# A change to a kernel

A Trainium2 kernel in Tile. Each change is traced through the code before it is run; then its result is given, and at the end why.

## The inputs

From the reference program:

~~~python
D_MODEL = 1024
BATCH = 1
SEQ = 512
DEPTH = 2
GRID_W = 64
CTX_LEN = 256
HEAD_DIM = 64
N_Q_HEADS = 8
N_KV_HEADS = 2
Q_PER_KV = N_Q_HEADS // N_KV_HEADS
ATTN_WIDTH = N_Q_HEADS * HEAD_DIM
KV_WIDTH = N_KV_HEADS * HEAD_DIM
WINDOW = 128
BLOCK = 128
ROPE_BASE = 10000.0
POOL_WINDOWS = (2, 4, 8, 16)
POOL_GROUP = 64
POOL_WIDTH = POOL_GROUP * len(POOL_WINDOWS)
CONV_WIDTH = 256
CONV_K = 31
N_BRANCH = 3
SPLIT_POOL = POOL_WIDTH
SPLIT_Q = SPLIT_POOL + ATTN_WIDTH
SPLIT_K = SPLIT_Q + KV_WIDTH
SPLIT_V = SPLIT_K + KV_WIDTH
SPLIT_CONV = SPLIT_V + 2 * CONV_WIDTH
IN_WIDTH = SPLIT_CONV + N_BRANCH * D_MODEL
D_FF = 4 * D_MODEL
ALPHA = (2 * DEPTH) ** 0.25
BETA = (8 * DEPTH) ** -0.25
LN_EPS = 1e-5
NEG = -1e30
kernel_name = "hybrid_pool_swa_conformer_deepnorm_dit"
_drawn_inputs = setup_inputs
def setup_inputs(seed: int = 0) -> dict:
    key = jax.random.key(seed)
    ks = jax.random.split(key, 32)
    f = jnp.float32
    D = D_MODEL
    def nrm(k, shape, s):
        return jax.random.normal(k, shape, f) * s
    return {
        "x": nrm(ks[0], (BATCH, SEQ, D), 1.0),
        "c": nrm(ks[1], (BATCH, D), 1.0),
        "ctx": nrm(ks[2], (BATCH, CTX_LEN, D), 1.0),
        "c_ctx": nrm(ks[3], (D,), 1.0),
        "w_mod": nrm(ks[4], (DEPTH, D, 6 * D), 0.5 * D ** -0.5),
        "b_mod": nrm(ks[5], (DEPTH, 6 * D), 0.02),
        "w_in": nrm(ks[6], (DEPTH, D, IN_WIDTH), D ** -0.5),
        "b_in": nrm(ks[7], (DEPTH, IN_WIDTH), 0.02),
        "pool_w": nrm(ks[8], (DEPTH, len(POOL_WINDOWS), POOL_GROUP, POOL_GROUP), POOL_GROUP ** -0.5),
        "pool_scale": 1.0 + nrm(ks[9], (DEPTH, POOL_WIDTH), 0.02),
        "w_pool_out": nrm(ks[10], (DEPTH, POOL_WIDTH, D), POOL_WIDTH ** -0.5),
        "attn_sink": nrm(ks[11], (DEPTH, N_Q_HEADS), 0.5),
        "w_attn_out": nrm(ks[12], (DEPTH, ATTN_WIDTH, D), ATTN_WIDTH ** -0.5),
        "conv_w": nrm(ks[13], (DEPTH, CONV_K, CONV_WIDTH), CONV_K ** -0.5),
        "conv_b": nrm(ks[14], (DEPTH, CONV_WIDTH), 0.02),
        "conv_ln_g": 1.0 + nrm(ks[15], (DEPTH, CONV_WIDTH), 0.02),
        "conv_ln_b": nrm(ks[16], (DEPTH, CONV_WIDTH), 0.02),
        "w_conv_out": nrm(ks[17], (DEPTH, CONV_WIDTH, D), CONV_WIDTH ** -0.5),
        "w_out": nrm(ks[18], (DEPTH, D, D), BETA * D ** -0.5),
        "ln1_g": 1.0 + nrm(ks[19], (DEPTH, D), 0.02),
        "ln1_b": nrm(ks[20], (DEPTH, D), 0.02),
        "w_mlp1": nrm(ks[21], (DEPTH, D, D_FF), D ** -0.5),
        "b_mlp1": nrm(ks[22], (DEPTH, D_FF), 0.02),
        "w_mlp2": nrm(ks[23], (DEPTH, D_FF, D), BETA * D_FF ** -0.5),
        "b_mlp2": nrm(ks[24], (DEPTH, D), 0.02),
        "ln2_g": 1.0 + nrm(ks[25], (DEPTH, D), 0.02),
        "ln2_b": nrm(ks[26], (DEPTH, D), 0.02),
    }
def setup_inputs(seed=0):
    import zlib
    import numpy as np
    out = dict(_drawn_inputs(seed))
    spreads = {}
    factors = {'ctx': 8.0,
     'c_ctx': 4.197,
     'b_mod': 3.352,
     'b_in': 8.0,
     'pool_scale': 8.0,
     'attn_sink': 8.0,
     'w_attn_out': 2.76,
     'conv_b': 8.0,
     'conv_ln_g': 8.0,
     'conv_ln_b': 8.0,
     'b_mlp1': 8.0,
     'b_mlp2': 8.0}
    for name, (base, spread) in spreads.items():
        noise = np.random.default_rng([zlib.crc32(name.encode()), seed]).standard_normal(out[name].shape)
        drawn = base * np.exp(spread * noise) if base else spread * noise
        out[name] = __import__('jax').numpy.asarray(drawn.astype(out[name].dtype))
    for name, factor in factors.items():
        out[name] = (out[name] * factor).astype(out[name].dtype)
    return out
~~~

## The kernel

This version passes the check below. Parts that the changes do not touch are left out, as marked.

~~~python
import heapq
from contextlib import ExitStack
import numpy as np
import concourse.bass as bass
import concourse.tile as tile
from concourse import mybir
from concourse._compat import with_exitstack
F32 = mybir.dt.float32
F32R = mybir.dt.float32r
AF = mybir.ActivationFunctionType
ALU = mybir.AluOpType
AX = mybir.AxisListType
PSUM = bass.MemoryType.PSUM
DRAM = bass.MemoryType.DRAM
P = 128
D = 1024
KD = D // P
TL, TC = 512, 256
TA = TL + TC
DEPTH = 2
NH, NKV, HD = 8, 2, 64
SCALE = HD ** -0.5
ALPHA = (2 * DEPTH) ** 0.25
EPS = 1e-5
NEG = -1e30
CK = 31
HALO = CK // 2
PADP = 8
RW = TL + 2 * PADP
RB = 5
NIN = 36
NF = 32
GRP = 4
NGRP = NF // GRP
NRING = 7
W_S = 3500
W_S3 = 12000
W_PT = 5000
W_CN = 10000
W_PV = 1800
NEXTRA = (4, 6)
W_CHAIN = ((51000, 33000, 45000, 45000, 45000, 45000),
           (30000, 42000, 30000, 30000),
           (35000, 35000, 35000, 35000, 80000, 60000))
ON_I0 = "G"
ON_I1 = "GV"
W_MOD = 13000
NST = 3
XTB = 6
WMB = 10
E_A = 100
E_B = 30
W_PP = 2800
W_PC = 0
MODV = (0, 2)
POST = 3
TAIL = 0
TAIL3 = 3
ON_L = "GV"
ON_C = "G"
MODVC = ()
W_VAL = 9000
EV_MOD = 3500
W_CONV0 = 145000
W_CONV1 = 118000
T_POOL, T_Q, T_K, T_V, T_A, T_B, T_G = 0, 2, 6, 7, 8, 10, 12
T_PRE = (T_A, T_B, T_A + 1, T_B + 1, T_POOL)
POOL_W = (2, 4, 8, 16)
SHUF = [(i + 16) % 32 for i in range(32)]
@with_exitstack
def backbone(ctx: ExitStack, tc: tile.TileContext, I: dict, out: bass.AP):
    nc = tc.nc
    V, S, G, T = nc.vector, nc.scalar, nc.gpsimd, nc.tensor
    cst = ctx.enter_context(tc.tile_pool(name="cst", bufs=1))
    ab = ctx.enter_context(tc.tile_pool(name="ab", bufs=1))
    dram = ctx.enter_context(tc.tile_pool(name="dram", bufs=1, space=DRAM))
    psa = ctx.enter_context(tc.tile_pool(name="psa", bufs=2, space=PSUM))
    cnt = {"n": 0}
    def uid(s):
        cnt["n"] += 1
        return f"{s}_{cnt['n']}"
    def bank(pool=None):
        return (pool or psa).tile([P, 512], F32, tag="ps", name=uid("ps"))
    def load(pool, ap, tag, **kw):
        t = pool.tile(list(ap.shape), F32, tag=tag, name=uid(tag), **kw)
        nc.sync.dma_start(out=t, in_=ap)
        return t
    ident = load(cst, I["ident"], "ident")
    idr = cst.tile([P, P], F32R, tag="idr", name="idr")
    V.tensor_copy(idr, ident)
    mhalf = cst.tile([P, 8], F32, tag="mhalf", name="mhalf")
    V.memset(mhalf, -0.5)
    unit = cst.tile([P, 2, 32], F32, tag="unit", name="unit")
# ... lines 94 to 96 left out
    sc = cst.tile([P, KD, 32], F32, tag="sc", name="sc")
    AB = [
        [ab.tile([P, KD, TA], F32R, tag=f"{n}{h}", name=f"act{n}{h}") for h in "hl"]
        for n in "ab"
    ]
    wp = ctx.enter_context(tc.tile_pool(name="wp", bufs=NRING))
    ring = {"n": 0, "lo": 0, "extra": None, "size": NRING, "on": "GGV", "early": 0}
    def raw():
        return wp.tile([P, 512], F32, tag="raw", name=uid("raw"), bufs=5)
    def weight_unit(ap):
        with tc.high_priority(ring["early"]):
            return weight_parts(ap)
    def weight_parts(ap):
        r = raw()
        nc.sync.dma_start(out=r, in_=ap)
        pool = wp if ring["n"] % ring["size"] < NRING else ring["extra"]
        ring["n"] += 1
        wh = pool.tile([P, 512], F32R, tag="wh", name=uid("wh"))
        wl = pool.tile([P, 512], F32R, tag="wl", name=uid("wl"))
        S.copy(wh, r)
        ring["lo"] += 1
        e = V if ring["on"][ring["lo"] % len(ring["on"])] == "V" else G
        e.tensor_tensor(out=wl, in0=r, in1=wh[:].bitcast(F32), op=ALU.subtract)
        return wh, wl
    def weight_a(ap):
        u = [weight_unit(ap[:, c:c + 512]) for c in range(0, ap.shape[1], 512)]
        def at(hl, k):
            return u[k // 4][hl][:, (k % 4) * P:(k % 4 + 1) * P]
        return at
    def mm_a_steps(w, x, ks, outs, w0=0, start=True, stop=True):
        for ps, sl in outs:
            for n, k in enumerate(ks):
                first, last = n == 0, n == len(ks) - 1
                for hl, xi in ((0, 0), (0, 1), (1, 0)):
                    T.matmul(ps, w(hl, w0 + n), x[xi][:, k, sl],
                             start=(start and first and hl == 0 and xi == 0),
                             stop=(stop and last and hl == 1))
                yield 3 * (sl.stop - sl.start)
    def mm_b_steps(ps, x, k0, n, tsl, w, cs=slice(0, 512)):
        for k in range(n):
            wh, wl = w[k][0][:, cs], w[k][1][:, cs]
            T.matmul(ps, x[0][:, k0 + k, tsl], wh, start=(k == 0), stop=False)
            T.matmul(ps, x[0][:, k0 + k, tsl], wl, start=False, stop=False)
            T.matmul(ps, x[1][:, k0 + k, tsl], wh, start=False, stop=(k == n - 1))
            yield 3 * (cs.stop - cs.start)
    modT = {}
    grow = {}
    def mod_steps(i, s, c0, n, chunk, psum=None, ps=None, row=None):
        q = n // 4
        ps = bank(psum) if ps is None else ps
        for k in range(KD):
            for j in range(4):
                if j == 0 or (j * q) % w.shape[-1] == 0:
                    w = chunk()
                    c = c0 + j * q
                    nc.sync.dma_start(out=w, in_=I["wmod"][i, s, k, :, c:c + w.shape[-1]])
                o = (j * q) % w.shape[-1]
                T.matmul(ps[32 * j:32 * j + 32, :q], sc[:, k, :], w[:, o:o + q],
                         start=(k == 0), stop=(k == KD - 1))
                if w.shape[-1] == q and j < 3:
                    yield
            yield
        mod_finish(i, s, c0, n, ps, row)
        yield
    def mod_sums_steps(i, s, chunk, psum):
        rows = 2 if i == 0 or s < 2 else 1
        acc = [chunk() for _ in range(rows)]
        for k in range(KD):
            w = chunk()
            nc.sync.dma_start(out=w, in_=I["wmod"][i, s, k])
            for r in range(rows):
                for h in range(2):
                    o, x = (t[:, h * 512:(h + 1) * 512] for t in (acc[r], w))
                    if k == 0:
                        V.tensor_scalar(out=o, in0=x, scalar1=sc[:, k, r:r + 1], scalar2=None, op0=ALU.mult)
                    else:
                        V.scalar_tensor_tensor(out=o, in0=x, scalar=sc[:, k, r:r + 1], in1=o,
                                               op0=ALU.mult, op1=ALU.add)
            yield
        ps = bank(psum)
        for r in range(rows):
            for j in range(4):
                T.matmul(ps[32 * j:32 * j + 32, :256], unit[:, r, :], acc[r][:, j * 256:(j + 1) * 256],
                         start=(r == 0), stop=(r == rows - 1))
        yield
        mod_finish(i, s, 0, D, ps, None)
        yield
    def mod_finish(i, s, c0, n, ps, row):
        q = n // 4
        if row is None:
            row = cst.tile([P, 256], F32, tag="row", name=uid("row"))
            nc.sync.dma_start(out=row, in_=I["bmod"][i, s])
        V.tensor_add(row, ps[:, :q], row)
        if s in (2, 5):
            V.tensor_scalar(out=row, in0=row, scalar1=(0.5 if s == 2 else 1.0) / ALPHA, scalar2=None,
                            op0=ALU.mult)
            d = dram.tile([2, D], F32, tag=f"g{i}{s}", name=uid("gd"))
            for j in range(4):
                nc.sync.dma_start(out=d[:, j * q:(j + 1) * q], in_=row[32 * j:32 * j + 2, :])
            grow[i, s] = d
        else:
# ... lines 198 to 200 left out
            if (i, s) not in modT:
                modT[i, s] = cst.tile([P, 2, KD], F32, tag=f"mT{i % 2}{s}", name=uid("mT"))
# ... lines 203 to 208 left out
    LS, CS = slice(0, TL), slice(TL, TA)
    def split(hi, lo, src, eh, el):
        if eh is S:
            S.copy(hi, src)
        else:
            eh.tensor_copy(hi, src)
        el.tensor_tensor(out=lo, in0=src, in1=hi.bitcast(F32), op=ALU.subtract)
    def stats(pool, n):
        return pool.tile([P, n, 6], F32, tag=f"st{n}", name=uid("st"), bufs=8 if n < 4 else 1)
    def ln_finish(pool, st, eps=EPS):
        mv = pool.tile([P, 2], F32, tag="mv", name=uid("mv"), bufs=6)
        V.bn_aggr(mv, st)
        rs = pool.tile([P, 3], F32, tag="rs", name=uid("rs"), bufs=6)
        V.tensor_scalar(out=rs[:, 0:1], in0=mv[:, 1:2], scalar1=eps, scalar2=None, op0=ALU.add)
        G.tensor_tensor(out=rs[:, 1:2], in0=rs[:, 0:1], in1=mhalf[:, 0:1], op=ALU.pow)
        V.scalar_tensor_tensor(out=rs[:, 2:3], in0=mv[:, 0:1], scalar=-1.0, in1=rs[:, 1:2],
                               op0=ALU.mult, op1=ALU.mult)
        return mv[:, 0:1], rs[:, 1:2], rs[:, 2:3]
    def ln_stats(pool, xt):
        st = stats(pool, 2)
        for h in range(2):
            V.bn_stats(st[:, h, :], xt[:, h * 512:(h + 1) * 512])
        return ln_finish(pool, st)
    def normalise(h, xt, nt, ln):
        mu, rs, nmr = ln
        if h == 0:
            V.tensor_scalar(out=nt, in0=xt, scalar1=mu, scalar2=rs, op0=ALU.subtract, op1=ALU.mult)
        else:
            S.activation(nt, xt, AF.Identity, bias=nmr, scale=rs)
    def modulate(pool, h, nt, i, s, st, dst, tt, onv):
        sh, scl = modT[i, s][:, st, :], modT[i, s + 1][:, st, :]
        ps = bank()
        for k in range(4):
            T.transpose(ps[:, k * P:(k + 1) * P], nt[:, k * P:(k + 1) * P], ident)
        hf = pool.tile([P, 4, P], F32, tag="hf", name=uid("hf"), bufs=2)
        for k in range(4):
# ... lines 245 to 249 left out
            else:
                S.activation(hf[:, k, :], src, AF.Identity, bias=sh[:, kk:kk + 1],
                             scale=scl[:, kk:kk + 1])
        sl = (slice(None), slice(4 * h, 4 * h + 4), slice(tt * P, (tt + 1) * P))
        split(dst[0][sl], dst[1][sl], hf[:, :, :], S, G)
    def glu(pool, scratch, j, ps_a, ps_b, b_in, st):
        n = TL if st == 0 else TC
        sg = scratch("sgb")
        S.activation(sg[:, :n], ps_b, AF.Sigmoid, bias=b_in[:, T_B + j:T_B + j + 1])
        gl = pool.tile([P, n + 2 * HALO], F32, tag=f"gl{st}", name=uid("gl"), bufs=2)
        G.memset(gl[:, 0:HALO], 0.0)
        G.memset(gl[:, HALO + n:], 0.0)
        mid = gl[:, HALO:HALO + n]
        S.activation(mid, ps_a, AF.Identity, bias=b_in[:, T_A + j:T_A + j + 1])
        G.tensor_tensor(out=mid, in0=mid, in1=sg[:, :n], op=ALU.mult)
        return gl
    def conv(pool, psum, cvec, gls, st):
        n = TL if st == 0 else TC
        ps = psum.tile([P, 1024], F32, tag="S", name=uid("cp"))
        accs = []
        for j in range(2):
            gl, run = gls[j, st], ps[:, j * 512:j * 512 + n]
            acc = pool.tile([P, n], F32, tag=f"ca{st}", name=uid("ca"), bufs=2)
            V.tensor_scalar(out=run, in0=gl[:, 0:n], scalar1=cvec[:, j, 0:1], scalar2=cvec[:, j, 31:32],
                            op0=ALU.mult, op1=ALU.add)
            for k in range(1, CK):
                V.scalar_tensor_tensor(out=run if k < CK - 1 else acc, in0=gl[:, k:k + n],
                                       scalar=cvec[:, j, k:k + 1], in1=run, op0=ALU.mult, op1=ALU.add)
            accs.append(acc)
        return accs
    def conv_norm(pool, scratch, cvec, accs, st, dst):
        n = TL if st == 0 else TC
        base = 0 if st == 0 else TL
        for b0 in range(0, n, 256):
            pt, pb = bank(), bank()
            for q in range(2):
                for j in range(2):
# ... lines 287 to 289 left out
            for q in range(2):
                x = pt[:, q * 256:(q + 1) * 256]
                sb = stats(pool, 1)
                V.bn_stats(sb[:, 0, :], x)
                mu, rs, _ = ln_finish(pool, sb)
                V.tensor_scalar(out=nt[:, q * 256:(q + 1) * 256], in0=x, scalar1=mu, scalar2=rs,
                                op0=ALU.subtract, op1=ALU.mult)
# ... lines 297 to 301 left out
            for j in range(2):
                g, b = cvec[:, j, 32:33], cvec[:, j, 33:34]
                y = scratch("cy")[:, :256]
                V.tensor_scalar(out=y, in0=pb[:, j * 256:(j + 1) * 256], scalar1=g, scalar2=b,
                                op0=ALU.mult, op1=ALU.add)
                sg = scratch("cs")[:, :256]
                S.activation(sg, y, AF.Sigmoid)
                V.tensor_mul(y, y, sg)
                sl = (slice(None), 2 + j, slice(base + b0, base + b0 + 256))
                split(dst[0][sl], dst[1][sl], y[:, :], V, G)
            yield 2000
    def pool_branch(scratch, j, ps, b_in, inv, st, dst):
# ... lines 314 to 339 left out
        for h in range(2):
            lvl = 2 * j + 1 + h
            r = slice(64 * h, 64 * h + 64)
            t = s[lvl]
            V.scalar_tensor_tensor(out=d[r, :], in0=t[r, PADP:PADP + n], scalar=1.0 / (1 << lvl),
# ... lines 345 to 348 left out
        sl = (slice(None), 4 + j, slice(base, base + n))
        split(dst[0][sl], dst[1][sl], d[:, :], V, G)
    def rope(sh, qf, cs):
        V.stream_shuffle(out=sh, in_=qf[:, LS], mask=SHUF)
        G.tensor_tensor(out=sh, in0=sh, in1=cs[:, 1, :], op=ALU.mult)
        V.tensor_mul(qf[:, LS], qf[:, LS], cs[:, 0, :])
        V.tensor_add(qf[:, LS], qf[:, LS], sh)
    def softmax_pv(pp, pss, g, Pt, vtiles, negm, sums, V_, sink, dst, qsl):
        es = pp.tile([P, 4], F32, tag="es", name=uid("es"), bufs=2)
# ... lines 358 to 368 left out
        def transposes(ns):
            big = pss.tile([P, 1024], F32, tag="S", name=uid("pt"))
            for n in ns:
                pt = big[:, (n % 2) * 512:(n % 2 + 1) * 512]
                for a in range(4):
                    T.transpose(pt[:, a * P:(a + 1) * P], Pt[a][:, n * P:(n + 1) * P], ident)
                pts.append(pt)
# ... lines 376 to 378 left out
        for n0 in range(0, nt, 2):
# ... lines 380 to 382 left out
            for n in ns:
                ph = pp.tile([P, 512], F32R, tag="pth", name=uid("pth"), bufs=2)
                pl = pp.tile([P, 512], F32R, tag="ptl", name=uid("ptl"), bufs=2)
# ... lines 386 to 394 left out
        t1 = pp.tile([P, 512], F32R, tag="pth", name=uid("pth"), bufs=2)[0:64, :].bitcast(F32)
        t1 = t1.rearrange("p (a q) -> p a q", a=4)
        S.copy(t1, po[64:128, :].rearrange("p (a q) -> p a q", a=4))
        ot = pp.tile([P, 2, P], F32, tag="ot", name=uid("ot"), bufs=1)
# ... lines 399 to 401 left out
        sl = (slice(None), slice(4 + 2 * g, 6 + 2 * g), qsl)
        split(dst[0][sl], dst[1][sl], ot[:, :, :], V, G)
    def attn_ctx(pp, pss, g, nb, Q, KH, KL, V_, nsink, sink, dst):
        qsl = slice(TL + nb * P, TL + (nb + 1) * P)
        s = pss.tile([P, 1024], F32, tag="S", name=uid("S"))
# ... lines 407 to 410 left out
        negm = pp.tile([P, 4], F32, tag="ngm", name=uid("ngm"), bufs=3)
        mx = pp.tile([P, 4], F32, tag="mx", name=uid("mx"), bufs=3)
        V.tensor_reduce(out=mx, in_=s.rearrange("p (a k) -> p a k", a=4), axis=AX.X, op=ALU.max)
        V.scalar_tensor_tensor(out=negm, in0=mx, scalar=-SCALE, in1=nsink[:, 4 * g:4 * g + 4],
                               op0=ALU.mult, op1=ALU.min)
        sums = pp.tile([P, 4], F32, tag="sums", name=uid("sums"), bufs=3)
        Pt = []
        for a in range(4):
            p = pp.tile([P, 640], F32, tag="P", name=uid("P"), bufs=8)
# ... lines 420 to 424 left out
    def attn_lat(pp, pss, g, n, Q, KH, KL, V_, nsink, sink, dst, masks):
# ... lines 426 to 430 left out
        negm = pp.tile([P, 4], F32, tag="ngm", name=uid("ngm"), bufs=3)
        mx = pp.tile([P, 4], F32, tag="mx", name=uid("mx"), bufs=3)
        sums = pp.tile([P, 4], F32, tag="sums", name=uid("sums"), bufs=3)
        Pt = []
        for a in range(4):
            s = pss.tile([P, 1024], F32, tag="S", name=uid("S"))
# ... lines 437 to 451 left out
            p = pp.tile([P, 640], F32, tag="P", name=uid("P"), bufs=8)
# ... lines 453 to 460 left out
    def tick(cols):
        pe["t"] += cols
        while pe["due"] and pe["due"][0][0] <= pe["t"]:
            drain(heapq.heappop(pe["due"])[2])
        if pe["pace"] is not None and pe["t"] >= pe["next"]:
            pe["next"] = pe["t"] + pe["every"]
            next(pe["pace"], None)
    def drain(steps):
        for cols in steps:
            tick(cols)
    def later(cols, steps):
        pe["n"] += 1
        heapq.heappush(pe["due"], (pe["t"] + cols, pe["n"], steps))
    def flush():
        while pe["due"]:
            drain(heapq.heappop(pe["due"])[2])
    def ready(left):
        while len(pe["due"]) > left:
            drain(heapq.heappop(pe["due"])[2])
    def pace(steps, every, start=0):
        pe["pace"], pe["every"], pe["next"] = steps, every, pe["t"] + start
    consts = {}
    def fetch(i):
        consts[i] = [load(cst, I[n] if n == "inv" else I[n][i], n)
                     for n in ("b_in", "cvec", "inv", "psc", "sink")]
    def w_phase(i, A, B, has_ctx, pre, todo):
        outs_all = [(0, LS), (1, CS)] if has_ctx else [(0, LS)]
        LC = [sl for _, sl in outs_all]
        W = TA if has_ctx else TL
        with ExitStack() as ph:
            sm = ph.enter_context(tc.tile_pool(name=f"smW{i}", bufs=1, reuse_waits="tile"))
# ... lines 492 to 494 left out
            nsink = sm.tile([P, NH], F32, tag="nsink", name=uid("nsink"))
            V.tensor_scalar(out=nsink, in0=sink, scalar1=-1.0, scalar2=None, op0=ALU.mult)
            bg = sm.tile([P, 3 * KD], F32, tag="bg", name=uid("bg"))
            V.tensor_scalar(out=bg, in0=b_in[:, T_G:], scalar1=0.5, scalar2=None, op0=ALU.mult)
            mg = ph.enter_context(tc.tile_pool(name=f"mg{i}", bufs=4 if todo else 6, reuse_waits="tile"))
            sgd = [dram.tile([P, W], F32, tag=f"sg{i}{m}", name=uid("sgd")) for m in range(KD)]
            mfd = [dram.tile([P, W], F32, tag=f"mf{i}{m}", name=uid("mfd")) for m in range(KD)]
            mix = ph.enter_context(ExitStack())
            kv = mix.enter_context(tc.tile_pool(name=f"kv{i}", bufs=1, reuse_waits="tile"))
            t12 = mix.enter_context(ExitStack())
            cp = t12.enter_context(tc.tile_pool(name=f"cp{i}", bufs=1, side="right", reuse_waits="tile"))
            def scratch(name):
                return cp.tile([P, RW], F32, tag="t", name=uid(name), bufs=RB)
# ... lines 508 to 512 left out
            psg = ph.enter_context(tc.tile_pool(name=f"psg{i}", bufs=2, space=PSUM, reuse_waits="tile"))
            pss = mix.enter_context(tc.tile_pool(name=f"pss{i}", bufs=2, space=PSUM, reuse_waits="tile"))
            if todo:
                pace((x for s in todo[:1] for x in mod_steps(i, s, 0, D, lambda: mg.tile(
                    [P, W], F32, tag="sg", name=uid("wm"))[:, :512])), 10000, 20000)
            def proj(t, sls):
                w = weight_a(I["win"][i, t])
                o = [(bank(psg)[:, :sl.stop - sl.start], sl) for sl in sls]
                drain(mm_a_steps(w, A, range(KD), o))
                return [x[0] for x in o]
            pend = []
            def gate_steps(m, b, w2=None, ks=(), done=None):
                t = KD * b + m
                w = weight_a(I["win"][i, T_G + t])
                g = mg.tile([P, W], F32, tag="sg", name=uid("sg"))
# ... lines 528 to 536 left out
                return g
            def piece(w, ks, w0, g, o, done):
                while ks[0] not in mixed:
                    yield None
                yield from branch_steps(w, ks, w0, g, [o], psg)
                if done:
                    done(g)
            def branch_steps(w, ks, w0, g, outs, pool):
                for _, sl in outs:
                    ps = bank(pool)[:, :sl.stop - sl.start]
                    yield from mm_a_steps(w, B, ks, [(ps, sl)], w0)
                    V.scalar_tensor_tensor(out=g[:, sl], in0=g[:, sl], scalar=1.0, in1=ps,
                                           op0=ALU.add, op1=ALU.mult)
# ... lines 550 to 554 left out
                def merge(m, e):
                    G.tensor_tensor(out=d[m], in0=d[m], in1=e, op=ALU.add)
                    nc.sync.dma_start(out=mfd[m], in_=d.pop(m))
# ... lines 558 to 565 left out
            def weight_half(m):
                w = weight_unit(I["wbr"][i, m][:, 0:4 * P])
                return lambda hl, k: w[hl][:, k * P:(k + 1) * P]
            mixed = set()
            other = gated_steps()
            def cover(cols):
                while cols > 0:
                    c = next(other, None)
                    if c is None:
                        return
                    tick(c)
                    cols -= c
            cs = load(kv, I["cs"], "cs")
            masks = kv.tile([P, 2, P], F32R, tag="masks", name=uid("masks"))
            KH = [kv.tile([P, TA], F32R, tag=f"kh{g}", name=uid("kh")) for g in range(NKV)]
            KL = [kv.tile([P, TA], F32R, tag=f"kl{g}", name=uid("kl")) for g in range(NKV)]
            V_ = kv.tile([P, 6, NKV, P], F32R, tag="V", name=uid("V"))
            def evac(ps, t):
                qf = kv.tile([P, TA], F32, tag="qf", name=uid("qf"))
                for st, p_ in enumerate(ps):
                    sl = (LS, CS)[st]
                    S.activation(qf[:, sl], p_, AF.Identity, bias=b_in[:, t:t + 1])
                return qf
            def query(Q, g, jj, temp):
                t = T_Q + 2 * g + jj
                qf = evac(proj(t, LC), t)
                rope(temp, qf, cs)
                for par in range(2):
                    r = slice(64 * par, 64 * par + 64)
                    ro = slice(64 - 64 * par, 128 - 64 * par)
                    q = Q[2 * jj + par]
                    S.copy(q[r, :W], qf[r, :W])
                    V.tensor_tensor(out=q[ro, :W], in0=qf[r, :W], in1=q[r, :W].bitcast(F32),
                                    op=ALU.subtract)
# ... lines 600 to 610 left out
            def values():
                pt = pss.tile([P, 1024], F32, tag="S", name=uid("vt"))
                for t in range(6):
                    T.transpose(pt[:, t * P:(t + 1) * P], vf[:, t * P:(t + 1) * P], ident)
                src = pt[:, :6 * P].rearrange("p (t g d) -> p t g d", t=6, g=NKV)
                for g in range(NKV):
                    for t in (slice(0, 4), slice(4, 6)):
                        vh, vl = (V_[:, t, g, c:c + 64] for c in (0, 64))
                        S.copy(vh, src[:, t, g, :])
                        V.tensor_tensor(out=vl, in0=src[:, t, g, :], in1=vh.bitcast(F32), op=ALU.subtract)
                yield 0
# ... lines 622 to 631 left out
            Q = [kv.tile([P, W], F32R, tag=f"q{a}", name=uid("q")) for a in range(4)]
# ... lines 633 to 637 left out
            def pool_products():
                for j in range(2):
                    pw = scratch("pw")[:, :P]
                    nc.sync.dma_start(out=pw, in_=I["poolw"][i, j])
                    pwh = cp.tile([P, P], F32R, tag="pwh", name=uid("pwh"))
                    pwl = cp.tile([P, P], F32R, tag="pwl", name=uid("pwl"))
# ... lines 644 to 668 left out
            pp = mix.enter_context(tc.tile_pool(name=f"pp{i}", bufs=1, side="right", reuse_waits="tile"))
            if todo:
                for _ in pe["pace"]:
                    pass
                pace((x for s in todo[1:] for x in mod_steps(i, s, 0, D, lambda: pp.tile(
                    [P, 256], F32, tag="wm", name=uid("wm"), bufs=3))), EV_MOD)
            def items():
                for g in range(NKV):
                    if g:
                        Q[:] = [kv.tile([P, W], F32R, tag=f"q{a}", name=uid("q")) for a in range(4)]
                        for jj in range(2):
                            query(Q, g, jj, pp.tile([P, TL], F32, tag="rt", name=uid("rt"), bufs=1))
                    for n in range(4):
                        yield attn_lat(pp, pss, g, n, Q, KH, KL, V_, nsink, sink, B, masks)
                        if has_ctx and n % 2:
                            yield attn_ctx(pp, pss, g, n // 2, Q, KH, KL, V_, nsink, sink, B)
            queue, flight = items(), {"n": 0, "scores": False, "busy": False, "products": None, "held": []}
            def launch():
                while flight["n"] < 2 and not flight["scores"] and not flight["busy"]:
                    flight["busy"] = True
                    x = next(queue, None)
                    flight["busy"] = False
                    if x is None:
                        return
                    flight["n"] += 1
                    flight["scores"] = True
                    later(0, block_steps(x))
            def block_steps(x):
                r = next(x, 0)
                if r is None:
                    flight["scores"] = False
                    later(0, block_steps(x))
                    launch()
# ... lines 702 to 707 left out
                elif r[0] == "products":
                    if flight["products"]:
                        flight["held"].append(resume(x))
                    else:
                        yield from resume(x)
# ... lines 713 to 715 left out
            def resume(x):
                flight["products"] = x
                yield from block_steps(x)
            launch()
            while pe["due"]:
                c = next(other, None)
                if c is None:
                    drain(heapq.heappop(pe["due"])[2])
                else:
                    tick(c)
# ... lines 726 to 730 left out
            pace(None, 0)
            ring["on"] = "GV"
            fin = ph.enter_context(tc.tile_pool(name=f"fin{i}", bufs=3, reuse_waits="tile"))
            drain(other)
            for m in range(KD):
                w = weight_a(I["wbr"][i, m][:, 4 * P:8 * P])
                g = fin.tile([P, W], F32, tag="g", name=uid("fg"))
                nc.sync.dma_start(out=g, in_=sgd[m])
                d = fin.tile([P, W], F32, tag="d", name=uid("fd"))
                nc.sync.dma_start(out=d, in_=mfd[m])
                drain(branch_steps(w, (4, 5, 6, 7), 0, g, outs_all, psg))
                V.tensor_add(d, d, g)
                split(A[0][:, m, :W], A[1][:, m, :W], d[:, :], S, G)
# ... lines 744 to 746 left out
            pace(None, 0)
    xres = {}
    def m_phase(i, A, B, has_ctx, last, todo):
        NT = 6 if has_ctx else 4
        ph = ExitStack()
        psp = ExitStack()
        wx = ph.enter_context(tc.tile_pool(name=f"wx{i}", bufs=NEXTRA[not has_ctx], reuse_waits="tile"))
        sm = ph.enter_context(tc.tile_pool(name=f"smM{i}", bufs=1, reuse_waits="tile"))
        bcp = ph.enter_context(tc.tile_pool(name=f"bc{i}", bufs=4, side="right", reuse_waits="tile"))
        psb = psp.enter_context(tc.tile_pool(name=f"psbM{i}", bufs=5, space=PSUM, reuse_waits="tile"))
        psm = psp.enter_context(tc.tile_pool(name=f"psmM{i}", bufs=1, space=PSUM, reuse_waits="tile"))
        ring.update(extra=wx, size=NRING + NEXTRA[not has_ctx], n=0)
        ws = [weight_unit(I["wout"][i, 0, k]) for k in range(KD)]
        b1 = load(sm, I["b1"][i], "b1")
        def bcast(ap, name):
            t = bcp.tile([P, D], F32, tag="bc", name=uid(name))
            nc.sync.dma_start(out=t, in_=ap.partition_broadcast(P))
            return t
        def rows(tag):
            return [sm.tile([P, D], F32, tag="R", name=uid(tag), bufs=NT) for _ in range(NT)]
        def temp(name):
            return sm.tile([P, 512], F32, tag="t5", name=uid(name), bufs=4)
        def half(src, h):
            t = temp("xh")
            nc.sync.dma_start(out=t, in_=src[:, h * 512:(h + 1) * 512])
            return t
        def post(y, st, lng, lnb, mode=POST):
            mu, rs, nmr = ln_finish(sm, st, EPS / ALPHA ** 2)
            for h in range(2):
                yh, hs = y[:, h * 512:h * 512 + 512], slice(h * 512, h * 512 + 512)
                if (mode >> h) & 1:
                    V.scalar_tensor_tensor(out=yh, in0=yh, scalar=mu, in1=lng[:, hs],
                                           op0=ALU.subtract, op1=ALU.mult)
                    V.scalar_tensor_tensor(out=yh, in0=yh, scalar=rs, in1=lnb[:, hs],
                                           op0=ALU.mult, op1=ALU.add)
                else:
                    S.activation(yh, yh, AF.Identity, bias=nmr, scale=rs)
                    V.tensor_mul(yh, yh, lng[:, hs])
                    G.tensor_tensor(out=yh, in0=yh, in1=lnb[:, hs], op=ALU.add)
        def norm_mod(y, li, s, tt, wait):
            ln = ln_stats(sm, y)
            for h in range(2):
                yh = y[:, h * 512:(h + 1) * 512]
                normalise(1, yh, yh, ln)
            p0 = tc.cur_priority
            def transposes():
                for h in range(2):
                    with tc.high_priority(tc.cur_priority - p0):
                        modulate(sm, h, y[:, h * 512:(h + 1) * 512], li, s, tt // 4, B, tt,
                                 MODVC if s == 0 else MODV)
                    yield 1024
            later(wait, transposes())
        gb = [bcast(grow[i, 2][st], "g1") for st in range(2 if has_ctx else 1)]
        lng, lnb = bcast(I["ln1_g"][i], "lng"), bcast(I["ln1_b"][i], "lnb")
        R = rows("R")
        sts = [stats(sm, 2) for _ in range(NT)]
        x1d = [dram.tile([P, D], F32, tag=f"x1_{i}_{tt}", name=uid("x1d")) for tt in range(NT)]
        passes = [(0, range(2)), (1, range(4)), (0, range(2, 4))]
        if has_ctx:
            passes = [(0, range(2)), (1, range(4)), (0, range(2, NT)), (1, range(4, NT))]
        seen = set()
        for h, tts in passes:
            if seen:
                ring["early"] = E_A
                ws = [weight_unit(I["wout"][i, h, k]) for k in range(KD)]
                ring["early"] = 0
            hs = slice(h * 512, (h + 1) * 512)
            for tt in tts:
                xh = half(xres[tt], h)
                ps = bank(psb)
                drain(mm_b_steps(ps, A, 0, KD, slice(tt * P, (tt + 1) * P), ws))
                V.tensor_mul(ps, ps, gb[tt // 4][:, hs])
                V.tensor_add(R[tt][:, hs], ps, xh)
                V.bn_stats(sts[tt][:, h, :], R[tt][:, hs])
                if tt in seen:
                    post(R[tt], sts[tt], lng, lnb)
                    nc.sync.dma_start(out=x1d[tt], in_=R[tt])
                    norm_mod(R[tt], i, 3, tt, W_CHAIN[0 if has_ctx else 1][tt])
                seen.add(tt)
        acc = None
        streams = [LS] + ([CS] if has_ctx else [])
        def hidden(ps, sl, ft, k):
            n = sl.stop - sl.start
            r = temp("hr")[:, :n]
            S.activation(r, ps, AF.Relu, bias=b1[:, ft:ft + 1])
            S.activation(r, r, AF.Square)
            split(A[0][:, k, sl], A[1][:, k, sl], r, V, V)
        def mlp1(ft, sls, w=None):
            w = w or weight_a(I["w1"][i, ft])
            for sl in sls:
                ps = bank(psb)[:, :sl.stop - sl.start]
                drain(mm_a_steps(w, B, range(KD), [(ps, sl)]))
                hidden(ps, sl, ft, ft % (2 * GRP))
        def mlp2(g, ws, tts, hs=(0, 1), outer=False):
            order = [(h, tt) for tt in tts for h in hs] if outer else [(h, tt) for h in hs for tt in tts]
            for h, tt in order:
                if (g, h) not in ws:
                    ws[g, h] = [weight_unit(I["w2"][i, g, h, k]) for k in range(GRP)]
                parts = [slice(0, 512)]
                if last and done.get((tt, h)) == NGRP - 1 and tt == NT - 1:
                    parts = [slice(0, 256), slice(256, 512)]
                pss = []
                for cs in parts:
                    pss.append(bank(psb)[:, cs])
                    drain(mm_b_steps(pss[-1], A, (g * GRP) % (2 * GRP), GRP, slice(tt * P, (tt + 1) * P),
                                     ws[g, h], cs))
                ps = pss[0]
                hs_ = slice(h * 512, (h + 1) * 512)
                a = acc[tt][:, hs_]
                done[tt, h] = done.get((tt, h), 0) + 1
                if done[tt, h] < NGRP:
                    V.tensor_add(a, ps, a)
                    if done[tt, h] == NGRP - 1:
                        V.tensor_mul(a, a, gb[tt // 4][:, hs_])
                        G.tensor_tensor(out=a, in0=a, in1=half(x1d[tt], h), op=ALU.add)
                    continue
                for cs, ps in zip(parts, pss):
                    V.tensor_mul(ps, ps, gb[tt // 4][:, hs_][:, cs])
                    V.tensor_add(a[:, cs], ps, a[:, cs])
                st = sts[tt]
                m = st.shape[1] // 2
                for n in range(m):
                    V.bn_stats(st[:, h * m + n, :], a[:, n * 512 // m:(n + 1) * 512 // m])
                if done[tt, 1 - h] < NGRP:
                    continue
                post(acc[tt], sts[tt], lng, lnb, POST if not last else TAIL3 if tt == NT - 1 else TAIL)
                if last:
                    for q in range(2):
                        qs = slice(q * 512, q * 512 + 512)
                        nc.sync.dma_start(out=out[tt * P:(tt + 1) * P, qs], in_=acc[tt][:, qs])
                    continue
                if tt < 4:
                    xres[tt] = dram.tile([P, D], F32, tag=f"x2_{i}_{tt}", name=uid("x2d"))
                    nc.sync.dma_start(out=xres[tt], in_=acc[tt])
                norm_mod(acc[tt], i + 1, 0, tt, W_CHAIN[2][tt])
        done = {}
        w = [weight_a(I["w1"][i, f]) for f in range(GRP)]
        acc = rows("acc")
        for t in acc:
            nc.sync.dma_start(out=t, in_=I["b2"][i].partition_broadcast(P))
        w2s = {}
        for n, sl in enumerate([slice(0, 256), slice(256, 512)] + ([CS] if has_ctx else [])):
            ready(2 if n == 0 or (n == 1 and has_ctx) else 0)
            for f in range(len(w)):
                mlp1(f, [sl], w[f])
            if n == 0 and not has_ctx:
                mlp2(0, w2s, range(2), (0,))
            if n == 1 and has_ctx:
                w.append(weight_a(I["w1"][i, GRP]))
                mlp1(GRP, [LS], w[GRP])
        ring["on"] = "GGV"
        if todo:
            pace((x for a in todo for x in mod_sums_steps(*a, lambda: bcp.tile(
                [P, D], F32, tag="bc", name=uid("wm")), psm)), W_MOD)
        for g in range(NGRP):
            if len(w) <= (g + 1) * GRP < NF:
                mlp1((g + 1) * GRP, streams)
            if g == NGRP - 2:
                if todo:
                    for _ in pe["pace"]:
                        pass
                pace(None, 0)
                gb = [bcast(grow[i, 5][st], "g2") for st in range(2 if has_ctx else 1)]
                lng, lnb = bcast(I["ln2_g"][i], "lng"), bcast(I["ln2_b"][i], "lnb")
                sts = [stats(sm, 4 if last and tt == NT - 1 else 2) for tt in range(NT)]
            if g == 0 and not has_ctx:
                mlp2(g, w2s, range(2, 4), (0,))
                mlp2(g, w2s, range(4), (1,))
            elif g < NGRP - 2 or (g == NGRP - 2 and not has_ctx):
                mlp2(g, w2s, range(NT))
            elif g == NGRP - 2:
                mlp2(g, w2s, range(4))
            else:
                ring["on"] = ON_L
                mlp2(g, w2s, range(4), outer=True)
                if has_ctx:
                    ring["on"] = ON_C
                    mlp2(g, w2s, range(4, NT))
                    w2s = {}
                    ring["early"] = E_B
                    mlp2(g - 1, w2s, range(4, NT))
                    ring["early"] = 0
            w2s = {k: v for k, v in w2s.items() if k[0] >= g}
            for f in range(1, GRP):
                if g + 1 < NGRP:
                    mlp1((g + 1) * GRP + f, streams)
        pre = None
        if not last:
            ws = [weight_a(I["win"][i + 1, t]) for t in T_PRE]
            pss = [bank(psb) for _ in T_PRE]
            for c in (0, 256):
                ready(2 if c else 4)
                for w, ps in zip(ws, pss):
                    drain(mm_a_steps(w, B, range(KD), [(ps[:, c:c + 256], slice(c, c + 256))]))
            flush()
            fetch(i + 1)
            pre = {"ps": pss, "close": psp.close}
        ring.update(extra=None, size=NRING, n=0)
        ph.close()
        if last:
            psp.close()
        return pre
    A, B = AB
    for tt in range(6):
        xres[tt] = I["x"][tt * P:(tt + 1) * P, :] if tt < 4 else I["ctx"][(tt - 4) * P:(tt - 3) * P, :]
    ring["on"] = "V"
    with tc.manual_schedule(engines={mybir.EngineType.PE}):
        psp = ExitStack()
        psb = psp.enter_context(tc.tile_pool(name="psb", bufs=5, space=PSUM, reuse_waits="tile"))
        with tc.tile_pool(name="init", bufs=1, reuse_waits="tile") as ip, \
                tc.tile_pool(name="psi", bufs=1, space=PSUM, reuse_waits="tile") as psi:
# ... lines 958 to 960 left out
            nT = ip.tile([P, KD, TA], F32, tag="nT", name="nT")
            xts = []
            for tt in range(6):
                xts.append(ip.tile([P, D], F32, tag="xt", name=uid("xt"), bufs=6))
                nc.sync.dma_start(out=xts[tt], in_=xres[tt])
            brow = load(ip, I["bmod0"], "brow")
            def mods(c):
                pm = bank(psi)
                for n, s in enumerate((1, 0)):
                    yield from mod_steps(0, s, c * 512, 512, lambda: ip.tile(
                        [P, 512], F32, tag="wm", name=uid("wm"), bufs=WMB), ps=pm[:, n * 256:n * 256 + 256],
                        row=brow[:, 2 * s + c, :])
            def scale_shift(ks, st, sl, e):
                for k in ks:
                    sh, scl = modT[0, 0][:, st, k:k + 1], modT[0, 1][:, st, k:k + 1]
                    S.activation(A[0][:, k, sl], nT[:, k, sl], AF.Identity, bias=sh, scale=scl)
                    V.tensor_scalar(out=nT[:, k, sl], in0=nT[:, k, sl], scalar1=scl, scalar2=sh,
                                    op0=ALU.mult, op1=ALU.add)
                    e.tensor_tensor(out=A[1][:, k, sl], in0=nT[:, k, sl], in1=A[0][:, k, sl].bitcast(F32),
                                    op=ALU.subtract)
            steps = mods(0)
            for tt in range(6):
                ln = ln_stats(ip, xts[tt])
                for h in range(2):
                    hs = xts[tt][:, h * 512:(h + 1) * 512]
                    normalise(h, hs, hs, ln)
                    ps = bank()
                    for k in range(4):
                        T.transpose(ps[:, k * P:(k + 1) * P], hs[:, k * P:(k + 1) * P], ident)
# ... lines 990 to 997 left out
            for _ in steps:
                pass
            pres = [bank(psb) for _ in T_PRE]
            for c in range(2):
                ring["on"] = (ON_I0, ON_I1)[c]
                ws = [weight_a(I["win"][0, t][:, c * 512:c * 512 + 512]) for t in T_PRE]
                scale_shift(range(4 * c, 4 * c + 4), 0, LS, V)
                steps = mods(1) if c == 0 else iter(())
                parts = [mm_a_steps(w, A, range(4 * c, 4 * c + 4), [(ps, LS)], start=not c, stop=c > 0)
                         for w, ps in zip(ws, pres)]
                for _ in range(4):
                    for p in parts:
# ... lines 1010 to 1018 left out
        for i in range(DEPTH):
            last = i == DEPTH - 1
            w_phase(i, A, B, not last, pre, () if i else (2, 3, 4))
            todo = [] if last else [(i, 5)] + [(i + 1, s) for s in range(6)]
            pre = m_phase(i, A, B, not last, last, todo)
            A, B = B, A
def _pack(inp):
    f = np.float32
    a = {k: np.asarray(v) for k, v in inp.items()}
    o = {"x": a["x"][0], "ctx": a["ctx"][0]}
    cT = np.zeros((P, KD, 32), f)
# ... lines 1030 to 1039 left out
    def cols(w, n):
        return w.reshape(DEPTH, KD, P, n, P).transpose(0, 3, 2, 1, 4).reshape(DEPTH, n, P, KD * P)
    o["win"] = cols(a["w_in"], NIN)
    o["b_in"] = a["b_in"].reshape(DEPTH, NIN, P).transpose(0, 2, 1)
# ... lines 1044 to 1057 left out
    o["wout"] = a["w_out"].reshape(DEPTH, KD, P, 2, 512).transpose(0, 3, 1, 2, 4)
    o["w1"] = cols(a["w_mlp1"], NF)
    o["b1"] = a["b_mlp1"].reshape(DEPTH, NF, P).transpose(0, 2, 1)
    o["w2"] = a["w_mlp2"].reshape(DEPTH, NGRP, GRP, P, 2, 512).transpose(0, 1, 4, 2, 3, 5)
    o["b2"] = a["b_mlp2"]
    for k in ("ln1_g", "ln1_b", "ln2_g", "ln2_b"):
# ... lines 1064 to 1071 left out
    sign = np.where(e < 16, f(-1), f(1))[:, None]
    o["cs"] = np.stack([np.cos(ang), np.sin(ang) * sign], axis=1).astype(f)
    q, k = np.arange(P)[:, None], np.arange(P)[None]
    o["masks"] = np.concatenate([np.where(k >= q, 0, NEG), np.where(k <= q, 0, NEG)], axis=1).astype(f)
    iv = np.zeros((P, 2, 16), f)
    for g, w in enumerate(POOL_W):
        tt = np.arange(8)
# ... lines 1079 to 1083 left out
    o["inv"] = iv
    return {k: np.ascontiguousarray(v, dtype=v.dtype) for k, v in o.items()}
def kernel(**inputs):
    import concourse.bacc as bacc
    from concourse.bass_utils import run_bass_kernel_spmd
    arrays = {f"in_{k}": v for k, v in _pack(inputs).items()}
    nc = bacc.Bacc("TRN2", target_bir_lowering=False, num_devices=1, dynamic_dma_scratch_size=512)
    I = {
        k[3:]: nc.dram_tensor(k, v.shape, mybir.dt.from_np(v.dtype), kind="ExternalInput").ap()
        for k, v in arrays.items()
    }
    out = nc.dram_tensor("out_0", (TL, D), F32, kind="ExternalOutput").ap()
    with tile.TileContext(nc) as tc:
        backbone(tc, I, out)
    r = run_bass_kernel_spmd(nc, [arrays], core_ids=[0])
    return np.asarray(r.results[0]["out_0"]).reshape(1, TL, D)
~~~

## The check

Each version is built for the chip and then run in the instruction-level simulator with its race detector on. The run must end, and the outputs must be finite and agree with the reference within bounds. A version can fail by a data race, a semaphore race, a deadlock, NaN or inf, wrong values, a read of memory that it has not written, or a refusal by the build. The simulator fills memory that was never written with NaN and refuses most reads of bytes that still belong to an earlier tile. Tile gives a tile its slot at its first write; tiles of one tag take their slots in the order in which the code first writes them, while other ready work may be reordered; a deadlock over slots is found when the kernel is built.

## Change 1, to the kernel above

~~~diff
--- before.py
+++ after.py
@@ -38,7 +38,7 @@
 W_PT = 5000
 W_CN = 10000
 W_PV = 1800
-NEXTRA = (4, 6)
+NEXTRA = (4, 8)
 W_CHAIN = ((51000, 33000, 45000, 45000, 45000, 45000),
            (30000, 42000, 30000, 30000),
            (35000, 35000, 35000, 35000, 80000, 60000))
@@ -132,12 +132,12 @@
                              start=(start and first and hl == 0 and xi == 0),
                              stop=(stop and last and hl == 1))
                 yield 3 * (sl.stop - sl.start)
-    def mm_b_steps(ps, x, k0, n, tsl, w, cs=slice(0, 512)):
+    def mm_b_steps(ps, x, k0, n, tsl, w, cs=slice(0, 512), start=True, stop=True):
         for k in range(n):
             wh, wl = w[k][0][:, cs], w[k][1][:, cs]
-            T.matmul(ps, x[0][:, k0 + k, tsl], wh, start=(k == 0), stop=False)
+            T.matmul(ps, x[0][:, k0 + k, tsl], wh, start=(start and k == 0), stop=False)
             T.matmul(ps, x[0][:, k0 + k, tsl], wl, start=False, stop=False)
-            T.matmul(ps, x[1][:, k0 + k, tsl], wh, start=False, stop=(k == n - 1))
+            T.matmul(ps, x[1][:, k0 + k, tsl], wh, start=False, stop=(stop and k == n - 1))
             yield 3 * (cs.stop - cs.start)
     modT = {}
     grow = {}
@@ -863,22 +863,46 @@
                 for cs, ps in zip(parts, pss):
                     V.tensor_mul(ps, ps, gb[tt // 4][:, hs_][:, cs])
                     V.tensor_add(a[:, cs], ps, a[:, cs])
-                st = sts[tt]
-                m = st.shape[1] // 2
-                for n in range(m):
-                    V.bn_stats(st[:, h * m + n, :], a[:, n * 512 // m:(n + 1) * 512 // m])
-                if done[tt, 1 - h] < NGRP:
-                    continue
-                post(acc[tt], sts[tt], lng, lnb, POST if not last else TAIL3 if tt == NT - 1 else TAIL)
-                if last:
-                    for q in range(2):
-                        qs = slice(q * 512, q * 512 + 512)
-                        nc.sync.dma_start(out=out[tt * P:(tt + 1) * P, qs], in_=acc[tt][:, qs])
-                    continue
-                if tt < 4:
-                    xres[tt] = dram.tile([P, D], F32, tag=f"x2_{i}_{tt}", name=uid("x2d"))
-                    nc.sync.dma_start(out=xres[tt], in_=acc[tt])
-                norm_mod(acc[tt], i + 1, 0, tt, W_CHAIN[2][tt])
+                finish(tt, h)
+        def finish(tt, h):
+            hs_ = slice(h * 512, (h + 1) * 512)
+            a, st = acc[tt][:, hs_], sts[tt]
+            m = st.shape[1] // 2
+            for n in range(m):
+                V.bn_stats(st[:, h * m + n, :], a[:, n * 512 // m:(n + 1) * 512 // m])
+            if done[tt, 1 - h] < NGRP:
+                return
+            post(acc[tt], sts[tt], lng, lnb, POST if not last else TAIL3 if tt == NT - 1 else TAIL)
+            if last:
+                for q in range(2):
+                    qs = slice(q * 512, q * 512 + 512)
+                    nc.sync.dma_start(out=out[tt * P:(tt + 1) * P, qs], in_=acc[tt][:, qs])
+                return
+            if tt < 4:
+                xres[tt] = dram.tile([P, D], F32, tag=f"x2_{i}_{tt}", name=uid("x2d"))
+                nc.sync.dma_start(out=xres[tt], in_=acc[tt])
+            norm_mod(acc[tt], i + 1, 0, tt, W_CHAIN[2][tt])
+        def context_end(g, ws):
+            tts = range(4, NT)
+            pss = {(tt, h): bank(psb) for tt in tts for h in range(2)}
+            for gg, first in ((g, True), (g - 1, False)):
+                for h in range(2):
+                    if (gg, h) not in ws:
+                        ring["early"] = E_B
+                        ws[gg, h] = [weight_unit(I["w2"][i, gg, h, k]) for k in range(GRP)]
+                        ring["early"] = 0
+                    for tt in tts:
+                        ps, hs_ = pss[tt, h], slice(h * 512, (h + 1) * 512)
+                        drain(mm_b_steps(ps, A, (gg * GRP) % (2 * GRP), GRP, slice(tt * P, (tt + 1) * P),
+                                         ws[gg, h], start=first, stop=not first))
+                        done[tt, h] += 1
+                        if not first:
+                            x1 = half(x1d[tt], h)
+                            V.tensor_add(ps, ps, acc[tt][:, hs_])
+                            V.tensor_mul(ps, ps, gb[1][:, hs_])
+                            V.tensor_add(acc[tt][:, hs_], ps, x1)
+                            finish(tt, h)
+                    del ws[gg, h]
         done = {}
         w = [weight_a(I["w1"][i, f]) for f in range(GRP)]
         acc = rows("acc")
@@ -887,13 +911,18 @@
         w2s = {}
         for n, sl in enumerate([slice(0, 256), slice(256, 512)] + ([CS] if has_ctx else [])):
             ready(2 if n == 0 or (n == 1 and has_ctx) else 0)
-            for f in range(len(w)):
+            for f in range(GRP):
                 mlp1(f, [sl], w[f])
-            if n == 0 and not has_ctx:
-                mlp2(0, w2s, range(2), (0,))
+            if not has_ctx:
+                if n == 0:
+                    mlp2(0, w2s, range(2), (0,))
+                    w.append(weight_a(I["w1"][i, GRP]))
+                mlp1(GRP, [sl], w[GRP])
             if n == 1 and has_ctx:
                 w.append(weight_a(I["w1"][i, GRP]))
                 mlp1(GRP, [LS], w[GRP])
+            if n == 2:
+                mlp1(GRP, [sl], w[GRP])
         ring["on"] = "GGV"
         if todo:
             pace((x for a in todo for x in mod_sums_steps(*a, lambda: bcp.tile(
@@ -921,11 +950,7 @@
                 mlp2(g, w2s, range(4), outer=True)
                 if has_ctx:
                     ring["on"] = ON_C
-                    mlp2(g, w2s, range(4, NT))
-                    w2s = {}
-                    ring["early"] = E_B
-                    mlp2(g - 1, w2s, range(4, NT))
-                    ring["early"] = 0
+                    context_end(g, {k: v for k, v in w2s.items() if k[0] == g})
             w2s = {k: v for k, v in w2s.items() if k[0] >= g}
             for f in range(1, GRP):
                 if g + 1 < NGRP:
~~~

### Trace

1. Hunks in order.
- `NEXTRA = (4, 8)`: pool `wx` of the context-free `m_phase` (i=1) goes from 6 to 8 slots each for `wh` and `wl`; ring size goes from 13 to 15.
- `mm_b_steps` gains `start`, `stop`, altering the PSUM flags only.
- The tail of `mlp2` moves into `finish(tt, h)`: `sts`, `acc`, `out`, `xres`, `norm_mod`.
- New `context_end(g, ws)`: four `psb` banks, ring units, `t5`, `done`, `gb[1]`.
- First MLP loop: `range(GRP)` replaces `range(len(w))`; `mlp1(GRP, ...)` is early in the context-free phase too, touching A slot 4.
- The call to `context_end` replaces two `mlp2` calls.

2. Space for `NEXTRA`. Phase i=1, bytes per partition:
- `ab`: 4 × 8×768×4 = 98304.
- `wp`: raw 5×2048 + 14×2048 = 38912.
- `wx`: 16×2048 = 32768.
- `smM1`: R 4×4096 = 16384, `t5` 8192, `hf` 4096, small tiles about 1000, so about 29700.
- `bcp`: 16384.
- `cst`: about 4600.

The total is about 220700. Active SBUF is 229376 by the Trainium skill's SBUF page, and the builder is given `dynamic_dma_scratch_size=512`. Does the page's 208 KiB (212992) bind instead? The unchanged init block needs 98304 + 38912 + 4600 + `nT` 24576 + `xt` 24576 + `brow` 2048 + `wm` 20480 = about 213500, already above 212992, and it builds. The carveout is therefore the small one. About 8 KB remain, so it fits.

3. Flags. Defaults give `start=(k == 0)` and `stop=(k == n - 1)`, so old callers are unchanged. In `context_end`, gg=7 runs `start=True, stop=False`: the first matmul at k=0 clears the bank and overwrites. Then gg=6 runs `start=False, stop=True` and adds. Could something clear the written-bits between? The four accumulators are four separate [P,512] fp32 tiles, one bank each. Matmuls interleaved by `tick` are transposes into `psa` banks. A `first_mm` clears only its own bank, so the partial sums survive.

4. Banks. `psa` 2 + `psb` 5 + `psm` 1 = 8, unchanged. `context_end` holds four `psb` tiles. They are made as (4,0),(4,1),(5,0),(5,1) but first written as (4,0),(5,0),(4,1),(5,1). A slot comes at first write, and 4 ≤ 5, so no fifth is wanted before one frees. Nothing in the loop calls `mlp1` or `mlp2`. Afterwards `pss = [bank(psb) for _ in T_PRE]` wants all five; they free after `V.tensor_add(acc[tt][:, hs_], ps, x1)`, whose inputs come from matmuls earlier on the PE. No cycle.

5. Arithmetic and `done`, i=0, tt=4. Groups 0..5 run `mlp2(g, w2s, range(NT))`, leaving done=6; g=6 runs only `range(4)`. Were these six partials scaled already? Scaling happens at `done == NGRP - 1` = 7, not reached, so `acc` is b2 plus six raw groups. gg=7 gives done 7 and touches no acc. gg=6 gives 8, and then (ps + acc) × gb[1] + x1. The old route gave (acc+ps7)×gb + x1 + ps6×gb, equal up to rounding. `gb` was reloaded from `grow[i, 5]` at g=6 with two entries when `has_ctx`, so `gb[1]` is the context gate. `x1d[4]` and `x1d[5]` were stored in the first half for every tt < NT=6.

6. Activations read. Group 7 uses `(7*4) % 8 = 4`, slots 4..7; group 6 uses slots 0..3. Is slot 0..3 at columns 512..767 still group 6? `mlp1` for 28..31 writes slots 4..7, and no `mlp1` runs at g=7 (`g + 1 < NGRP` is false). It is intact.

7. Weights. The dict passed keeps only `k[0] == g`: (7,0),(7,1), both loaded by `mlp2(g, w2s, range(4), outer=True)`. The leftover (6,*) entries, whose slots have been recycled, are filtered away, so gg=6 reloads. Ring size is 11 and the (7,*) weights hold 8 units. Does loading (6,0) need a slot held by a later reader? The code writes (6,0) after all four gg=7 products, (6,1) after the (6,0) products; only earlier PE work gates them. No slot deadlock. `del ws[gg, h]` acts on the copy after use.

8. `finish`. For (4,0) in gg=6, `bn_stats` writes index 0, then `done[4,1]=7 < 8` returns. For (4,1) it writes index 1, `done[4,0]=8`, and `post` runs with both statistics present. In `mlp2` the call closes the loop body, so `return` acts like the old `continue`. Names `acc`, `sts`, `lng`, `lnb`, `done` are closures bound before the first call. For last, tt=3, `st.shape[1] // 2` = 2 still matches `stats(sm, 4)`.

9. Operand rules. `V.tensor_add(ps, ps, acc...)` has one PSUM and one SBUF input with fp32 output; `V.tensor_mul` with `gb[1]` is the same; the last add reads one PSUM input. The Trainium skill's PSUM page allows one PSUM tensor input on VectorE. The same-bank matmul to VectorE handover is a tracked tile dependency. `x1` is one of four `t5` slots and is read at once.

10. Deferred transposes. Context tiles finish at tt=4 then 5, pushed with 80000 and 60000, about 92000 and 98000 columns after g=7's start. tt=3 is due near 49152+35000 = 84152. The heap order thus leaves context last for `ready(4)` and `ready(2)`, and `modT[i+1, ...]` was drained at g=6.

11. First loop with context. Before: n=2 iterated five entries, including `mlp1(4,[CS],w[4])`. Now it is four plus `if n == 2: mlp1(GRP, [sl], w[GRP])`. Same products. In the loop at g=0, `len(w)=5 <= 4` is false, so nothing repeats.

12. First loop without context. n=0: `mlp1` 0..3 on 0:256, `mlp2(0, range(2), (0,))`, then `w[4]` is appended and `mlp1(4)` runs on 0:256. n=1: `ready(0)`, `mlp1` 0..3 and `mlp1(4)` on 256:512. All of LS is covered once; g=0 skips ft=4, then `mlp1` 5..7 follow. At g=1, `5 <= 8` runs ft=8. Does slot 4 clobber something? Group 0 sits in slots 0..3, and the `wout` products reading A slot 4 precede it in code. B columns 0:256 were ready for 0..3 as well.

13. Ring, i=1. Units: `wout` 0..23, w[0..3] 24..31, w2(0,0) 32..35, w[4] 36,37, w2(0,1) 38..41. Live at once: 8+4+2 = 14 ≤ 15. Unit 36 (`wp`) reuses 21's slot; unit 37 (`wx`) reuses 22's; both are finished `wout` units. Unit 39 reuses 24, but it is written only after w[0]'s last product at n=1. No cycle. With the old size 13 the 14 live units would not have fitted, which explains the constant.

14. Parts of `modulate` and `mod_finish` are left out; the change does not alter their arguments.

15. Weighing. No fault was found. The riskiest new access is the two-stage accumulation across four open `psb` banks, closed by `start=first, stop=not first` on whole-bank tiles with five slots. The ring at 14 of 15 and about 8 KB of SBUF margin come next. The forecast is a pass, with unprinted allocations the remaining risk.

Verdict before the run: it passes the check (chance of passing: 88 in 100).

### Result

The version passed the check. It also gave the right result on a Trainium2 chip.

## Why change 1 passed

A near version deadlocked:

~~~text
DeadlockException: Deadlock detected!
Tile wh_1912_10638 (needed by I-10640, InstTensorCopy from kernel.py::116) is waiting for a slot of tag 'wh' of pool 'wx0' (bufs=4); all of that tag's slots are held by wh_1855_10308, wh_1858_10314, wh_1861_10320, wh_1872_10398.
Tile raw_1940_10760 (needed by I-10761, InstDMACopy from kernel.py::111) is waiting for a slot of tag 'raw' of pool 'wp' (bufs=5); all of that tag's slots are held by raw_1911_10636, raw_1914_10642, raw_1921_10708, raw_1924_10714, raw_1937_10754.
[cut]
~~~

From that version to this one:

~~~diff
--- before.py
+++ after.py
@@ -39,5 +39,5 @@
 W_CN = 10000
 W_PV = 1800
-NEXTRA = (4, 6)
+NEXTRA = (4, 8)
 W_CHAIN = ((51000, 33000, 45000, 45000, 45000, 45000),
            (30000, 42000, 30000, 30000),
@@ -112,5 +112,5 @@
         pool = wp if ring["n"] % ring["size"] < NRING else ring["extra"]
         ring["n"] += 1
-        wh = pool.tile([P, 512], F32R, tag="wh", name=uid("wh")); import traceback; print("UNIT", cnt["n"], ring["n"], [f.lineno for f in traceback.extract_stack()[-6:-1]])
+        wh = pool.tile([P, 512], F32R, tag="wh", name=uid("wh"))
         wl = pool.tile([P, 512], F32R, tag="wl", name=uid("wl"))
         S.copy(wh, r)
@@ -912,11 +912,16 @@
         for n, sl in enumerate([slice(0, 256), slice(256, 512)] + ([CS] if has_ctx else [])):
             ready(2 if n == 0 or (n == 1 and has_ctx) else 0)
-            for f in range(len(w)):
+            for f in range(GRP):
                 mlp1(f, [sl], w[f])
-            if n == 0 and not has_ctx:
-                mlp2(0, w2s, range(2), (0,))
+            if not has_ctx:
+                if n == 0:
+                    mlp2(0, w2s, range(2), (0,))
+                    w.append(weight_a(I["w1"][i, GRP]))
+                mlp1(GRP, [sl], w[GRP])
             if n == 1 and has_ctx:
                 w.append(weight_a(I["w1"][i, GRP]))
                 mlp1(GRP, [LS], w[GRP])
+            if n == 2:
+                mlp1(GRP, [sl], w[GRP])
         ring["on"] = "GGV"
         if todo:
@@ -946,5 +951,5 @@
                 if has_ctx:
                     ring["on"] = ON_C
-                    context_end(g, w2s)
+                    context_end(g, {k: v for k, v in w2s.items() if k[0] == g})
             w2s = {k: v for k, v in w2s.items() if k[0] >= g}
             for f in range(1, GRP):
~~~

The place most easily broken is the weight ring in the phase with context. It has 7 slots in `wp` plus 4 in `wx0`. After g=6, `w2s` still holds the (6,0) and (6,1) entries, because the filter is `k[0] >= g`. `context_end` multiplies by group 6 last.

The near version called `context_end(g, w2s)`. The test `if (gg, h) not in ws` then found (6,h) and read the old units, so their slots could not be released until the group 6 products in `context_end`.

The uid spacing fits this. `wh_1855`, `wh_1858`, `wh_1861` are the last three units of (6,0). Eight names later (`bank` and `xh` for four tiles), `wh_1872` is the first of (6,1). These fill all four `wx0` slots. Counting the names on through the rest of g=6, ft=29 and ft=30 makes `wh_1912` the first unit of ft=31. The ft=31 products stand before `context_end` in the manually ordered PE stream, so the slots wait on PE work that waits on the slots. The five blocked `raw` slots follow from that.

Passing `{k: v for k, v in w2s.items() if k[0] == g}` hides the old entries. Group 6 is fetched again, its old units end with g=6's `range(4)` products, and only the 8 units of group 7 are kept. The deciding rule comes from the message and the code: a slot stays held until its tile's last reader.

The trace in hindsight. The forecast was right. Step 7 decided it: the leftover (6,*) entries "are filtered away, so gg=6 reloads", with 8 of 11 units live. The near version's deadlock confirms that this filter carries the build. Recounted: 14 live units against 15 in step 13, 84152 in step 10, four of five `psb` banks in step 4, and about 220700 of 229376 bytes in step 2.

The pass settles the space margin, whose small tiles were estimated partly from left-out lines, and the two-stage accumulation, which also ran correctly on the chip. Step 14 set aside `modulate` and `mod_finish` as left out.

To carry over. When a change moves the last use of cached ring tiles later, check which dictionary entries survive to that use, and count the ring units written between their load and that use against the ring's slots, given that the engine's order is fixed.
